# A change to a kernel

A Trainium2 kernel in raw Bass. Each change is traced through the code before it is run; then its result is given, and at the end why.

## The inputs

From the reference program:

~~~python
D_MODEL = 1024
BATCH = 1
SEQ = 512
DEPTH = 1
N_META = 16
BLOCK = 128
WINDOW = 128
PAD_FRONT = BLOCK - N_META
ATTN_HEADS = 8
ATTN_KV_HEADS = 2
HEAD_DIM = 64
ROPE_THETA = 10000.0
ATTN_Q_W = ATTN_HEADS * HEAD_DIM
ATTN_KV_W = ATTN_KV_HEADS * HEAD_DIM
GLA_HEADS = 4
GLA_KEY_DIM = 64
GLA_VAL_DIM = 128
GLA_K_W = GLA_HEADS * GLA_KEY_DIM
GLA_V_W = GLA_HEADS * GLA_VAL_DIM
GLA_GATE_RANK = 16
GLA_GATE_NORM = 16.0
GLA_CHUNK = 64
N_GROUPS = 4
EXPERTS_PER_GROUP = 8
EXPERT_TOP_K = 2
EXPERT_FF = 256
NORM_EPS = 1e-6
MASK_VALUE = -1e30
IN_WIDTHS = (ATTN_Q_W, ATTN_KV_W, ATTN_KV_W,
             GLA_K_W, GLA_K_W, GLA_V_W, GLA_V_W,
             GLA_GATE_RANK,
             D_MODEL, D_MODEL)
IN_TOTAL = sum(IN_WIDTHS)
kernel_name = "hybrid_swa_sink_gla_hmoe_meta"
_drawn_inputs = setup_inputs
def setup_inputs(seed: int = 0) -> dict:
    key = jax.random.key(seed)
    ks = jax.random.split(key, 20)
    f32 = jnp.float32
    def nrm(k, shape, scale):
        return jax.random.normal(k, shape, f32) * scale
    L = DEPTH
    E = EXPERTS_PER_GROUP
    return {
        "x": nrm(ks[0], (BATCH, SEQ, D_MODEL), 1.0),
        "meta_tokens": nrm(ks[1], (N_META, D_MODEL), 1.0),
        "norm1_w": 1.0 + nrm(ks[2], (L, D_MODEL), 0.02),
        "w_in": nrm(ks[3], (L, D_MODEL, IN_TOTAL), D_MODEL ** -0.5),
        "q_norm_w": 1.0 + nrm(ks[4], (L, HEAD_DIM), 0.02),
        "k_norm_w": 1.0 + nrm(ks[5], (L, HEAD_DIM), 0.02),
        "attn_sinks": nrm(ks[6], (L, ATTN_HEADS), 0.5),
        "gla_gate_up": nrm(ks[7], (L, GLA_GATE_RANK, GLA_K_W), GLA_GATE_RANK ** -0.5),
        "gla_gate_bias": nrm(ks[8], (L, GLA_K_W), 0.02),
        "gla_norm_w": 1.0 + nrm(ks[9], (L, GLA_VAL_DIM), 0.02),
        "w_attn_branch": nrm(ks[10], (L, ATTN_Q_W, D_MODEL), ATTN_Q_W ** -0.5),
        "w_gla_branch": nrm(ks[11], (L, GLA_V_W, D_MODEL), GLA_V_W ** -0.5),
        "w_out": nrm(ks[12], (L, D_MODEL, D_MODEL), D_MODEL ** -0.5),
        "norm2_w": 1.0 + nrm(ks[13], (L, D_MODEL), 0.02),
        "router_group": nrm(ks[14], (L, D_MODEL, N_GROUPS), D_MODEL ** -0.5),
        "router_expert": nrm(ks[15], (L, N_GROUPS, D_MODEL, E), D_MODEL ** -0.5),
        "expert_w_gate": nrm(ks[16], (L, N_GROUPS, E, D_MODEL, EXPERT_FF), D_MODEL ** -0.5),
        "expert_w_up": nrm(ks[17], (L, N_GROUPS, E, D_MODEL, EXPERT_FF), D_MODEL ** -0.5),
        "expert_w_down": nrm(ks[18], (L, N_GROUPS, E, EXPERT_FF, D_MODEL), EXPERT_FF ** -0.5),
    }
def setup_inputs(seed=0):
    import zlib
    import numpy as np
    out = dict(_drawn_inputs(seed))
    spreads = {}
    factors = {'q_norm_w': 8.0,
     'k_norm_w': 7.59,
     'attn_sinks': 8.0,
     'gla_gate_bias': 7.129,
     'gla_norm_w': 3.216,
     'norm2_w': 2.89}
    for name, (base, spread) in spreads.items():
        noise = np.random.default_rng([zlib.crc32(name.encode()), seed]).standard_normal(out[name].shape)
        drawn = base * np.exp(spread * noise) if base else spread * noise
        out[name] = __import__('jax').numpy.asarray(drawn.astype(out[name].dtype))
    for name, factor in factors.items():
        out[name] = (out[name] * factor).astype(out[name].dtype)
    return out
~~~

## The kernel

This version passes the check below. Parts that the changes do not touch are left out, as marked.

~~~python
from contextlib import ExitStack
import numpy as np
import concourse.bass as bass
from concourse import mybir
F32 = mybir.dt.float32
F32R = mybir.dt.float32r
BF16 = mybir.dt.bfloat16
U32 = mybir.dt.uint32
I32 = mybir.dt.int32
ALU = mybir.AluOpType
ACT = mybir.ActivationFunctionType
AX = mybir.AxisListType
D = 1024
T = 512
P = 128
NB = T // P
KT = D // P
NM = 16
XC = NM + T
HQ, HKV, DH = 8, 2, 64
# ... lines 21 to 23 left out
RANK = 16
NG, EPG, FF = 4, 8, 256
NE = NG * EPG
EPS = 1e-6
SCALE = DH ** -0.5
NEG = -1e30
CW = 256
# ... lines 31 to 36 stand in the diff
ROWS_BANKS = (0, 1, 2, 3)
W_BANKS = (4, 7)
OH_BANK = (5, 6)
SCATTER_BANKS = (4, 7, 5, 6)
LAST_BANKS = (0, 1, 2, 3, 4, 5, 6, 7)
QA, KA, QG, KG, VG, RG, GD, GA, GG = 0, 512, 768, 1024, 1280, 1792, 2304, 2320, 3344
LOGITS = 2 * NG + NE
WO = 22
# ... lines 45 to 51 left out
def shape_tables():
# ... lines 53 to 59 left out
    own = np.where(j <= i, 0.0, NEG)
# ... lines 61 to 79 left out
class Banks:
# ... lines 81 to 85 left out
    def take(self, pe, family, name):
        ring = self.families[family]
        b = ring[self.turn[family] % len(ring)]
        self.turn[family] += 1
        if self.uses[b]:
            pe.wait_ge(self.free[b], self.uses[b])
        self.uses[b] += 1
        self.where[name] = (b, self.uses[b])
        return self.tiles[b]
    def done(self, name):
        return self.full[self.where[name][0]]
    def filled(self, name):
        b, n = self.where[name]
        return self.full[b], n
    def get(self, name):
        return self.tiles[self.where[name][0]]
    def read(self, name):
        return self.free[self.where[name][0]]
# ... lines 104 to 106 left out
def weight_chunks():
    out = [("gd", GD, RANK, KT), ("qg", QG, CW, KT), ("kg", KG, CW, KT), ("vg", VG, CW, KT), ("vg", VG + CW, CW, KT),
           ("kva", KA, CW, KT), ("qa", QA, CW, KT), ("qa", QA + CW, CW, KT), ("rg", RG, CW, KT), ("rg", RG + CW, CW, KT)]
    for q in range(4):
        out += [("ga", GA + q * CW, CW, KT), ("gg", GG + q * CW, CW, KT)]
    for half in range(2):
        out += [("wg", half * 512, 512, 4), ("wa", half * 512, 512, 4)]
    out += [("wo", q * CW, CW, KT) for q in range(4)]
# ... lines 115 to 119 left out
def split_buffer(c):
    return c % 2 if c < WO else (2, 3, 0, 1)[c - WO]
def last_unit(c):
    kind = CHUNKS[c][0]
    if kind in ("gd", "kg", "vg", "kva"):
# ... lines 125 to 132 stand in the diff
    s += [("prep", 6), ("unit", 5, 0), ("kdm",), ("unit", 5, 1), ("kd", 0), ("unit", 5, 2), ("kd", 1), ("unit", 5, 3), ("kd", 2),
          ("unit", 5, "m"), ("krope",)]
    s += [("prep", 7), ("unit", 6, 0), ("kd", 3), ("kv", -1), ("unit", 6, 1), ("kv", 0), ("unit", 6, 2), ("kv", 1), ("unit", 6, 3)]
    s += [("prep", 8)]
    for b in range(NB):
# ... lines 138 to 143 left out
    s += [("prep", 9), ("unit", 8, 0), ("attT", 0), ("kT",), ("unit", 8, 1), ("attT", 1), ("qrope", 2)]
    s += [("unit", 9, 0), ("glao", 0), ("qT", 0), ("qrope", 3), ("unit", 8, 2), ("attT", 2)]
    s += [("unit", 9, 1), ("glao", 1), ("qT", 1), ("ognorm", 0), ("unit", 8, 3), ("attT", 3), ("prep", 10)]
# ... lines 147 to 178 left out
def layer_kernel(nc, x, meta_tokens, norm1_w, w_in, q_norm_w, k_norm_w, attn_sinks, gla_gate_up, gla_gate_bias,
                 gla_norm_w, w_attn_branch, w_gla_branch, w_out, norm2_w, router_rows, norm2_rows,
                 expert_w_gate, expert_w_up, expert_w_down, table, triangle, rows_hbm, out):
    with ExitStack() as ctx:
        def sb(name, shape, dt=F32):
            return ctx.enter_context(nc.sbuf_tensor(name, shape, dt))
        def sem(name):
            return ctx.enter_context(nc.semaphore(name))
# ... lines 187 to 208 left out
        def at(name, offset, shape, dt=F32):
            size = int(np.prod(shape[1:])) * 4
            assert offset + size <= arena_size, (name, offset, size, arena_size)
            return nc.alloc_sbuf_tensor_at(name, shape, dt, offset=arena_start + offset)
        K1 = 1024
        wraw = [at(f"wraw{i}", i * 8 * K1, [P, KT * CW]) for i in range(2)]
        whi = [at(f"whi{i}", (16 + 8 * i) * K1, [P, KT * CW], F32R) for i in range(2)]
        wlo = [at(f"wlo{i}", (32 + 8 * i) * K1, [P, KT * CW], F32R) for i in range(2)]
        xhi = at("xhi", 48 * K1, [P, KT, XC], F32R)
        xlo = at("xlo", 48 * K1 + 16896, [P, KT, XC], F32R)
        G = 82 * K1
# ... lines 220 to 236 left out
        vg = at("vg", G + 32 * K1, [P, NB, 512])
# ... lines 238 to 244 left out
        Q = G + 64 * K1 + 256
        qT = at("qT", Q, [P, 4, T])
        xm = at("xm", Q, [NM, D])
        xmf = at("xmf", Q + 4 * K1, [P, KT, NM])
        Y = Q + 8 * K1
# ... lines 250 to 254 left out
        vgm = at("vgm", Y + 14 * K1, [NM, 512])
# ... lines 256 to 259 left out
        def more(name, shape, dt=F32):
            t = at(name, place[0], shape, dt)
            place[0] += (int(np.prod(shape[1:])) * (2 if dt == BF16 else 4) + 31) // 32 * 32
            return t
        v_tok = more("v_tok", [P, NB, P])
# ... lines 265 to 274 stand in the diff
        bm = more("bm", [P, 2, NM])
        kgm = at("kgm", 81 * K1, [NM, CW])
# ... lines 277 to 282 stand in the diff
        g_l = g_q1
        xj = at("xj", G + 32 * K1, [NM, D])
        reset = at("reset", Y + 16 * K1, [P, T])
        xnT = [at(f"xnT{i}", 4 * i * K1, [P, KT, P]) for i in range(2)]
# ... lines 287 to 326 left out
        banks = Banks(tiles, [sem(f"bank{i}_full") for i in range(8)], [sem(f"bank{i}_free") for i in range(8)],
                      {"unit": [0, 1, 2], "S": [3, 4], "T": [5, 6], "O": [7]})
        s_x = [sem(f"x{b}_loaded") for b in range(NB)]
        s_meta = sem("meta_loaded")
        s_early = sem("table_loaded")
        s_const = sem("constants_loaded")
# ... lines 333 to 338 stand in the diff
        s_set2 = sem("gate_rows_set")
        s_reset = sem("chunk_starts_set")
        s_sumsq = sem("x_squares_summed")
        s_mean = sem("x_means")
        s_rstd = sem("x_rstd")
        s_xr = sem("x_scaled")
        s_xhi = sem("xT_hi")
        s_xlo = sem("meta_xT_lo")
# ... lines 347 to 418 left out
                return w_gla_branch[0, :, c0:c0 + n].rearrange("(k p) n -> p k n", p=P)
            if kind == "wo":
                return w_out[0, :, c0:c0 + n].rearrange("(k p) n -> p k n", p=P)
            return w_in[0, :, c0:c0 + n].rearrange("(p k) n -> p k n", k=KT)
# ... lines 423 to 428 stand in the diff
            m = n - k
            return (m // 8, m % 8 // 2, m % 2)
        def chain(eng, s):
            count = [0]
            def link(ins):
                count[0] += 1
                ins.then_inc(s, 1)
                eng.wait_ge(s, count[0])
# ... lines 437 to 441 left out
        consts = [(cst[:, 0:P], table[:, 0:P]), (norm1_1[:, :], norm1_w), (cst[:, P:], table[:, P:]),
# ... lines 443 to 452 left out
                  (gate_up[0:RANK, :], gla_gate_up[0]), (gate_up[RANK:RANK + 1, :], gla_gate_bias),
                  (norm2_r[:, :], norm2_rows), (router[:, :, :], router_rows),
                  (k_tok[:, 0, :], triangle)]
# ... lines 456 to 459 left out
        def _(pe):
            def mm3(ps, lhi, llo, rhi, rlo, kt):
                for k in range(kt):
                    nc.tensor.matmul(ps, lhi(k), rhi(k), start=(k == 0), stop=False)
# ... lines 464 to 469 stand in the diff
            def first_outputs():
                pair = []
                for c in (WO, WO + 1):
                    pe.wait_ge(s_lo, c + 1)
                    ps = banks.take(pe, "unit", ("unit", c, 0))
                    pair.append((ps, w_view(whi[split_buffer(c)], c), w_view(wlo[split_buffer(c)], c)))
                for ks in (range(KT - 1), (KT - 1,)):
                    for ps, wh, wl in pair:
                        for k in ks:
                            pe.wait_ge(s_mhi, k + 1)
                            nc.tensor.matmul(ps[:, 0:CW], mhi[:, k, 0:P], wh[:, k, :], start=(k == 0), stop=False)
                            nc.tensor.matmul(ps[:, 0:CW], mhi[:, k, 0:P], wl[:, k, :], start=False, stop=False)
                    for i, (ps, wh, wl) in enumerate(pair):
                        for k in ks:
                            pe.wait_ge(s_mlo, k + 1)
                            last = nc.tensor.matmul(ps[:, 0:CW], mlo[:, k, 0:P], wh[:, k, :], start=False, stop=(k == KT - 1))
# ... lines 486 to 492 stand in the diff
                    for half in range(2):
                        ps = banks.take(pe, "unit", ("norm1", half))
                        nc.tensor.matmul(ps[:, :], ones[0:1, :].bitcast(F32), norm1_1[:, half * 512:(half + 1) * 512],
                                         start=True, stop=True).then_inc(banks.done(("norm1", half)), 1)
                    for b in range(NB):
                        pe.wait_ge(s_xr, b + 1)
                        for half in range(2):
                            ps = banks.take(pe, "unit", ("xT", b, half))
                            for k in range(4):
                                src = xr[:, b, :].rearrange("p (c k) -> p k c", k=KT)[:, 4 * half + k, :]
                                last = nc.tensor.transpose(ps[:, k * P:(k + 1) * P], src, ident)
                            last.then_inc(banks.done(("xT", b, half)), 1)
                elif kind == "xm" and step[1] == 1:
                    pe.wait_ge(s_xr, NB + 1)
                    ps = banks.take(pe, "T", "xmT")
                    for k in range(KT):
                        src = xm[:, :].rearrange("p (c k) -> p k c", k=KT)[:, k, :]
                        last = nc.tensor.transpose(ps[:, k * NM:(k + 1) * NM], src, ident[0:NM, 0:NM])
                    last.then_inc(banks.done("xmT"), 1)
                elif kind == "unit":
                    _, c, u = step
                    name, c0, n, kt = CHUNKS[c]
                    if c in (WO, WO + 1) and u == 0:
# ... lines 516 to 540 stand in the diff
                                pe.wait_ge(*banks.emptied(("ogT" if name == "wg" else "oT", b)))
                        ih, il = (oghi, oglo) if name == "wg" else (ohi, olo)
                        ps = banks.take(pe, "unit", step)
                        last = mm3(ps[:, :], cols(wh, u * P, (u + 1) * P), cols(wl, u * P, (u + 1) * P),
                                   cols(ih, 0, T), cols(il, 0, T), 4)
                    else:
                        ps = banks.take(pe, "unit", step)
                        last = mm3(ps[:, 0:n], cols(mhi, u * P, (u + 1) * P), cols(mlo, u * P, (u + 1) * P),
                                   cols(wh, 0, n), cols(wl, 0, n), KT)
                    last.then_inc(banks.done(step), 1)
                elif kind == "gates":
# ... lines 552 to 554 left out
                    ps = banks.take(pe, "unit", ("z", j))
# ... lines 556 to 686 left out
                elif kind in ("oT", "ogT"):
# ... lines 688 to 692 left out
                    src = o_tok[:, :] if kind == "oT" else rgs[:, b, :]
# ... lines 694 to 881 left out
        def _(sp):
            def load_w(c):
                if c >= 2:
                    sp.wait_ge(s_lo, c - 1)
                sp.dma_start(w_view(wraw[c % 2], c), w_source(c)).then_inc(s_w[c % 2], 16)
# ... lines 887 to 892 left out
            sp.dma_start(xm[:, :], meta_tokens).then_inc(s_meta, 16)
            for dst, src in consts[EARLY_DMAS:]:
                sp.dma_start(dst, src).then_inc(s_const, 16)
            for c in range(2, NCHUNK):
                load_w(c)
            def load(pair, s, gate_up, slots=(0, 1)):
                for j in slots:
                    e = pair * 2 + j
                    for i, w in ((0, expert_w_gate), (1, expert_w_up)) if gate_up else ((2, expert_w_down),):
                        src = w[0].rearrange("g e a n -> (g e) a n")[bass.ds(e, 1), :, :]
                        src = src.rearrange("o (p k) n -> p (o k) n", p=P) if gate_up else \
                            src.rearrange("o (k p) n -> p (o k) n", p=P)
                        sp.dma_start(we[s][j][i][:, :, :], src).then_inc((s_wgu if gate_up else s_wd)[s], 16)
# ... lines 906 to 939 left out
        def _(act):
            link = chain(act, s_act)
            for dst, src in consts[:EARLY_DMAS]:
                act.dma_start(dst, src).then_inc(s_early, 16)
            norms = [0]
            def squares(src, rows, width):
# ... lines 946 to 948 left out
                nc.scalar.activation(n_sq[0:rows, 0:width], src, ACT.Square).then_inc(s_square, 1)
# ... lines 950 to 954 left out
            for step in SCHEDULE:
                kind = step[0]
                if kind in ("prep", "hi"):
                    c = step[1]
# ... lines 959 to 967 stand in the diff
                    squares(k_tok[:, :, :].rearrange("p b c -> p (b c)"), P, NB * P)
                    squares(km[:, 0:P], NM, P)
                elif kind == "qrope":
                    b = step[1]
# ... lines 972 to 978 left out
                elif kind == "xT":
                    act.wait_ge(s_set, 1)
                    nc.scalar.activation(rstd[:, 15:16], stat[:, 15:16], ACT.Square)
                    for half in range(2):
                        act.wait_ge(*banks.filled(("norm1", half)))
                        nc.scalar.activation(norm1_b[:, half * 512:(half + 1) * 512], banks.get(("norm1", half))[:, :],
                                             ACT.Copy).then_inc(banks.read(("norm1", half)), 1)
# ... lines 986 to 989 left out
                    for b in range(NB):
                        for half in range(2):
                            act.wait_ge(*banks.filled(("xT", b, half)))
                            nc.scalar.activation(xhi[:, 4 * half:4 * half + 4, NM + b * P:NM + (b + 1) * P],
                                                 banks.get(("xT", b, half))[:, :].rearrange("p (k t) -> p k t", k=4),
                                                 ACT.Copy).then_inc(s_xhi, 1)
                elif kind == "xm" and step[1] == 0:
                    act.wait_ge(s_meta, 16)
                    nc.scalar.activation(xj[:, :], xm[:, :], ACT.Square,
# ... lines 999 to 1005 stand in the diff
                    if name == "wa":
                        j = c0 // P + u
                        act.wait_ge(s_mer, j + 1)
                        nc.scalar.activation(mhi[:, j, :], sig_a[:, j, :], ACT.Copy).then_inc(s_mhi, 1)
                        continue
                    if name == "vg" and c == 4 or name == "qa" and c == 7 or name in ("wg", "wo"):
                        continue
                    if name in ("ga", "gg") and (c, u) == (10, 0):
                        act.wait_ge(*banks.filled(("glao", NB - 1)))
                    if (c, u) == (11, 0):
                        act.wait_ge(s_ogn, NB)
                    act.wait_ge(*banks.filled(step))
# ... lines 1018 to 1039 stand in the diff
                        o = (c - 8) * CW
                        nc.scalar.activation(rgs[:, u, o:o + CW], ps[:, 0:CW], ACT.Exp, scale=-1.0).then_inc(s_re, 1)
                    else:
                        j = (c - 10) // 2 * 2 + u
                        dst = sig_a if name == "ga" else sig_g
                        nc.scalar.activation(dst[:, j, :], ps[:, :], ACT.Exp, scale=-1.0).then_inc(banks.read(step), 1)
                elif kind == "z":
                    act.wait_ge(s_const, (CONST_DMAS - EARLY_DMAS) * 16)
                    for j in range(3):
                        act.wait_ge(*banks.emptied(("z", j) if j < 2 else "zm"))
                        dst, src = (g_l[:, j, :], g_d[:, j, :]) if j < 2 else (lm[:, :, :], zm[:, :, :])
                        link(nc.scalar.activation(dst, src, ACT.Exp, scale=-1.0))
                    for j in range(3):
                        dst = g_l[:, j, :] if j < 2 else lm[:, :, :]
                        nc.scalar.activation(dst, dst, ACT.Ln, bias=1.0).then_inc(s_l, 1)
# ... lines 1055 to 1065 left out
                elif kind == "glao":
                    b = step[1]
                    act.wait_ge(*banks.filled(step))
                    nc.scalar.activation(og[b][:, :], banks.get(step)[:, :], ACT.Copy).then_inc(banks.read(step), 1)
                elif kind == "kT":
                    act.wait_ge(*banks.filled("kT"))
                    nc.scalar.activation(kT[:, NM:XC], banks.get("kT")[:, :], ACT.Copy).then_inc(banks.read("kT"), 1)
                    act.wait_ge(*banks.filled("kTm"))
                    nc.scalar.activation(kT[:, 0:NM], banks.get("kTm")[:, 0:NM], ACT.Copy).then_inc(banks.read("kTm"), 1)
                elif kind == "qT":
                    b = step[1]
                    act.wait_ge(*banks.filled(step))
                    ps = banks.get(step)[:, :].rearrange("p (i t) -> p i t", i=4)
                    nc.scalar.activation(qT[:, :, b * P:(b + 1) * P], ps, ACT.Copy).then_inc(banks.read(step), 1)
# ... lines 1080 to 1091 left out
                elif kind == "PT":
                    _, b, i = step
                    name = ("PT", b, i, 0)
                    act.wait_ge(*banks.filled(name))
# ... lines 1096 to 1100 left out
                    nc.scalar.activation(ptm[0][:, :], ps[0:NM, 256:384], ACT.Copy).then_inc(banks.read(name), 1)
                elif kind in ("oT", "ogT"):
                    b = step[1]
                    act.wait_ge(*banks.filled(step))
                    dst, s = (ohi, s_ohi) if kind == "oT" else (oghi, s_oghi)
                    ps = banks.get(step)[:, :].rearrange("p (j t) -> p j t", j=4)
                    nc.scalar.activation(dst[:, :, b * P:(b + 1) * P], ps, ACT.Copy).then_inc(s, 1)
                elif kind == "hT":
                    n = step[1]
                    q, b = n % 4, n // 4
                    if n in (0, 3):
                        act.wait_ge(s_lo, WO + (3 if n == 0 else 4))
                    if q == 0 and b >= 2:
                        act.wait_ge(*banks.filled(("logits", b - 2)))
                    act.wait_ge(*banks.filled(step))
                    nc.scalar.activation(xnT[b % 2][:, 2 * q:2 * q + 2, :], banks.get(step)[:, 0:CW].rearrange("p (k t) -> p k t", k=2),
                                         ACT.Copy).then_inc(banks.read(step), 1)
# ... lines 1118 to 1121 left out
                    if n == 4 * NB - 1:
                        nc.scalar.activation(ident_b[:, :], ident, ACT.Copy).then_inc(s_ident, 1)
# ... lines 1124 to 1136 left out
            def onehot_out(j, m):
                for s in range(2):
                    act.wait_ge(s_ohTm[s], m + 1)
                    nc.scalar.activation(onehotT[j % 3][s][:, :, :].rearrange("p b t -> p (b t)"), flipped[s],
                                         ACT.Copy).then_inc(s_ohT[s], 1)
# ... lines 1142 to 1144 left out
            with act.Fori(0, rounds) as r:
                def hidden_out(s, n):
                    act.wait_ge(s_hTm[s], n + 1)
                    nc.scalar.activation(hT[s][:, :, :].rearrange("p f t -> p (f t)"),
                                         tiles[H_BANK[s]][:, 0:2 * P], ACT.Copy).then_inc(s_hT[s], 1)
                for i in range(BODIES):
# ... lines 1151 to 1163 left out
                    for s in range(2):
                        act.wait_ge(s_down[s], n + 1)
                        for half in range(2):
                            nc.scalar.activation(y_hi[s][:, half * 512:(half + 1) * 512],
                                                 tiles[DOWN_BANKS[s][half]][:, :], ACT.Copy).then_inc(s_yhi[s], 1)
        @block.vector
        def _(dve):
            link = chain(dve, s_dve)
            norms = [0]
            def norm_mean(src, rows, groups, width):
# ... lines 1174 to 1176 left out
                dve.wait_ge(s_square, norms[0])
                if norms[0] > 2:
                    dve.wait_ge(s_norm, norms[0] - 2)
                link(nc.vector.tensor_reduce(mean, src, AX.X, ALU.add))
                nc.vector.tensor_scalar(mean, mean, 1.0 / width, EPS,
# ... lines 1182 to 1187 stand in the diff
            def bc(t, shape, axis=2):
                return t.unsqueeze(axis).to_broadcast(shape)
            def first_of(n, limit, hits, count, out):
                link(nc.vector.tensor_tensor_scan(count, ones[:, 0:n].bitcast(F32), hits, 0.0, ALU.mult, ALU.add))
                link(nc.vector.scalar_tensor_tensor(out, count, limit, hits, ALU.is_le, ALU.mult))
            def weigh(b):
                dve.wait_ge(s_rexp, 2 * b + 2)
                link(nc.vector.scalar_tensor_tensor(b1[:, b, 10:11], b1[:, b, 9:10], 1.0, b1[:, b, 8:9], ALU.add, ALU.mult))
# ... lines 1196 to 1199 left out
                link(nc.vector.scalar_tensor_tensor(e_tmp[:, b, :], second[:, b, :], b1[:, b, 11:12], in_group[:, b, :],
                                                    ALU.mult, ALU.add))
# ... lines 1202 to 1204 left out
                link(nc.vector.tensor_tensor(rest, weight, parts[:, :, :, 0], ALU.subtract))
                link(nc.vector.tensor_copy(parts[:, :, :, 1], rest))
                nc.vector.tensor_tensor(parts[:, :, :, 2], rest, parts[:, :, :, 1], ALU.subtract).then_inc(s_info, 1)
            def row_number(j, m, s):
# ... lines 1209 to 1211 left out
                nc.vector.tensor_scalar(row_block[:, s:s + 1], slots[:, 0:1], 2.0 * T, None, ALU.add).then_inc(s_block[s], 1)
                dve.wait_ge(s_block[s], m + 1)
                nc.vector.tensor_tensor(row_no[:, 2 * j + s:2 * j + s + 1], slots[:, 1:2], row_block[:, s:s + 1],
                                        ALU.add).then_inc(s_idx[s], 1)
            for step in SCHEDULE:
# ... lines 1217 to 1225 stand in the diff
                    for b in range(NB):
                        for ahead in (0, 1) if b == 0 else (b + 1,):
                            if ahead < NB:
                                dve.wait_ge(s_sumsq, ahead + 1)
                                nc.vector.tensor_scalar(stat[:, ahead:ahead + 1], stat[:, ahead:ahead + 1], 1.0 / D, EPS,
                                                        ALU.mult, ALU.add).then_inc(s_mean, 1)
# ... lines 1232 to 1234 left out
                    for b in range(NB):
                        for half in range(2):
                            dve.wait_ge(s_xhi, 2 * b + half + 1)
                            cols_ = slice(NM + b * P, NM + (b + 1) * P)
                            nc.vector.tensor_tensor(xlo[:, 4 * half:4 * half + 4, cols_],
                                                    banks.get(("xT", b, half))[:, :].rearrange("p (k t) -> p k t", k=4),
                                                    xhi[:, 4 * half:4 * half + 4, cols_].bitcast(F32), ALU.subtract)\
                                .then_inc(banks.read(("xT", b, half)), 1)
                elif kind == "xm" and step[1] == 0:
                    dve.wait_ge(s_sumsq, NB + 1)
                    nc.vector.tensor_scalar(stat[0:NM, NB:NB + 1], stat[0:NM, NB:NB + 1], 1.0 / D, EPS,
                                            ALU.mult, ALU.add).then_inc(s_mean, 1)
                    dve.wait_ge(s_rstd, NB + 1)
                    nc.vector.tensor_scalar(xm[:, :], xm[:, :], rstd[0:NM, NB:NB + 1], None, ALU.mult).then_inc(s_xr, 1)
                elif kind == "xm":
                    dve.wait_ge(s_const, (CONST_DMAS - EARLY_DMAS) * 16)
                    dve.wait_ge(*banks.filled("xmT"))
                    ps = banks.get("xmT")[:, 0:KT * NM].rearrange("p (k m) -> p k m", k=KT)
# ... lines 1253 to 1267 stand in the diff
                    elif name == "rg":
                        dve.wait_ge(s_re, RG_ORDER.index((c, u)) + 1)
                        r = rgs[:, u, (c - 8) * CW:(c - 7) * CW]
                        link(nc.vector.tensor_scalar(r, r, 1.0, None, ALU.add))
                        link(nc.vector.reciprocal(r, r))
                        nc.vector.tensor_tensor(r, banks.get(step)[:, 0:CW], r, ALU.mult).then_inc(banks.read(step), 1)
                    elif name in ("wa", "wg"):
# ... lines 1275 to 1277 left out
                        dve.wait_ge(*banks.filled(step))
                        nc.vector.tensor_tensor(t, banks.get(step)[:, :], t, ALU.mult).then_inc(banks.read(step), 1)
                        if name == "wa":
                            dve.wait_ge(*banks.emptied(step))
                            dve.wait_ge(*banks.emptied(("unit", c - 1, u)))
                            nc.vector.tensor_tensor(t, t, sig_g[:, j, :], ALU.add).then_inc(s_mer, 1)
                            dve.wait_ge(s_mhi, j + 1)
                            nc.vector.tensor_tensor(mlo[:, j, :], t, mhi[:, j, :].bitcast(F32), ALU.subtract).then_inc(s_mlo, 1)
                    elif name == "wo":
                        dve.wait_ge(*banks.filled(step))
                        nc.vector.tensor_tensor(h[:, u, c0:c0 + n], banks.get(step)[:, 0:n], h[:, u, c0:c0 + n],
                                                ALU.add).then_inc(banks.read(step), 1)
                elif kind == "z":
                    dve.wait_ge(s_const, (CONST_DMAS - EARLY_DMAS) * 16)
                    nc.vector.tensor_scalar(nsinks[:, :], sinks[:, :], -1.0, None, ALU.mult).then_inc(s_set, 1)
                    for j in range(2):
                        dve.wait_ge(*banks.filled(("z", j)))
                        ps = banks.get(("z", j))
                        link(nc.vector.tensor_single_scalar(g_q3[:, j, :], ps[:, :], 0.0, ALU.min))
                        nc.vector.scalar_tensor_tensor(g_d[:, j, :], g_q3[:, j, :], -2.0, ps[:, :], ALU.mult, ALU.add)\
                            .then_inc(banks.read(("z", j)), 1)
                    dve.wait_ge(*banks.filled("zm"))
# ... lines 1300 to 1302 left out
                    nc.vector.scalar_tensor_tensor(zf, bf, -2.0, ps, ALU.mult, ALU.add).then_inc(banks.read("zm"), 1)
# ... lines 1304 to 1316 left out
                    nc.vector.tensor_tensor(dv, bv, bv[:, :, GC // 2:GC // 2 + 1].to_broadcast(full), ALU.subtract).then_inc(s_diff, 1)
                    nc.vector.tensor_tensor(k4, bv[:, :, GC - 1:GC].to_broadcast(full), bv, ALU.subtract).then_inc(s_diff, 1)
                    nc.vector.tensor_tensor(lm[:, :, :], zm[:, :, NM - 1:NM].to_broadcast([P, 2, NM]), zm[:, :, :],
                                            ALU.subtract).then_inc(s_diff, 1)
# ... lines 1321 to 1327 left out
                elif kind == "attT":
                    b = step[1]
                    dve.wait_ge(*banks.filled(step))
                    if b >= 2:
                        dve.wait_ge(*banks.filled(("glao", b - 2)))
                    nc.vector.tensor_tensor(att[b % 2][:, :, :], banks.get(step)[:, :].rearrange("p (h i) -> p h i", h=GH),
                                            C("att_mask").unsqueeze(1).to_broadcast([P, GH, P]), ALU.mult)\
                        .then_inc(banks.read(step), 1)
                elif kind == "kdm":
                    dve.wait_ge(*banks.filled("kdm"))
                    dve.wait_ge(*banks.emptied(("unit", 2, "m")))
                    nc.vector.tensor_tensor(kdm[:, :], banks.get("kdm")[0:NM, 0:CW], kgm[:, :], ALU.mult).then_inc(banks.read("kdm"), 1)
                elif kind == "kd":
                    dve.wait_ge(*banks.filled(step))
                    nc.vector.tensor_copy(kd[:, step[1], :], banks.get(step)[:, 0:CW]).then_inc(banks.read(step), 1)
                elif kind == "kv":
                    c = step[1]
                    dve.wait_ge(*banks.filled(step))
                    ps = banks.get(step)
                    if c < 0:
                        nc.vector.tensor_copy(st[:, 0, :, :], ps[:, 0:2 * GV].rearrange("p (j v) -> p j v", j=2))\
                            .then_inc(banks.read(step), 1)
                    else:
# ... lines 1351 to 1356 left out
                        last.then_inc(banks.read(step), 1)
# ... lines 1358 to 1371 left out
                elif kind == "S":
# ... lines 1373 to 1375 left out
                    for j in range(2):
# ... lines 1377 to 1381 left out
                        dve.wait_ge(*banks.filled(name))
                        if n >= 4:
                            dve.wait_ge(*banks.filled(("PT",) + head_before(n, 4)))
                        nc.vector.tensor_tensor_reduce(out=prob[n % 4][:, c0:272], in0=banks.get(name)[:, c0:272],
                                                       in1=C("mask")[:, c0:272], scale=1.0, scalar=-3.0e38,
                                                       op0=ALU.add, op1=ALU.max, accum_out=st_[:, 0, :])\
                            .then_inc(banks.read(name), 1)
# ... lines 1389 to 1391 left out
                elif kind == "PT":
                    _, b, i = step
                    name = ("PT", b, i, 1)
                    dve.wait_ge(*banks.filled(name))
# ... lines 1396 to 1400 left out
                    nc.vector.tensor_copy(ptm[1][:, :], ps[0:NM, 256:384]).then_inc(banks.read(name), 1)
                elif kind == "onorm":
# ... lines 1403 to 1408 left out
                    if b:
                        dve.wait_ge(*banks.filled(("oT", b - 1)))
                    nc.vector.tensor_tensor(o_tok[:, :].rearrange("p (h d) -> p h d", d=DH),
                                            banks.get(("PV", b))[:, :].rearrange("p (h d) -> p h d", d=DH),
                                            st_[:, 4, :].unsqueeze(2).to_broadcast([P, HQ, DH]), ALU.mult)\
                        .then_inc(banks.read(("PV", b)), 1)
                elif kind in ("oT", "ogT"):
                    b = step[1]
                    dst, hi, s = (olo, ohi, s_ohi) if kind == "oT" else (oglo, oghi, s_oghi)
# ... lines 1418 to 1421 left out
                    nc.vector.tensor_tensor(dst[:, :, cb], banks.get(step)[:, :].rearrange("p (j t) -> p j t", j=4),
                                            hi[:, :, cb].bitcast(F32), ALU.subtract).then_inc(banks.read(step), 1)
                elif kind == "rstd":
# ... lines 1425 to 1427 left out
                    nc.vector.tensor_scalar(b1[:, b, 4:5], b1[:, b, 4:5], 1.0 / D, EPS, ALU.mult, ALU.add).then_inc(s_m2, 1)
                elif kind == "route":
# ... lines 1430 to 1435 left out
                    dve.wait_ge(*banks.filled(("logits", b)))
                    nc.vector.tensor_tensor(logits[:, b, :], banks.get(("logits", b))[:, 0:LOGITS], C("pad"),
                                            ALU.add).then_inc(banks.read(("logits", b)), 1)
# ... lines 1439 to 1449 left out
                    nc.vector.scalar_tensor_tensor(chosen[:, b, :], in_group[:, b, :], best[:, b, 1:2], second[:, b, :],
                                                   ALU.is_gt, ALU.add).then_inc(s_choice, 1)
                    dve.wait_ge(s_r2, b + 1)
                    link(nc.vector.tensor_scalar(b1[:, b, 6:7], group_max[:, b, 0:1], b1[:, b, 5:6], -1.0, ALU.mult, ALU.mult))
                    nc.vector.tensor_tensor(b1[:, b, 7:8], best[:, b, 1:2], best[:, b, 0:1], ALU.subtract).then_inc(s_rdiff, 1)
# ... lines 1455 to 1464 left out
            nc.vector.scalar_tensor_tensor(rank[:, :, :], ps[:, 0:NB * NE].rearrange("p (b e) -> p b e", e=NE), 1.0,
                                           chosen[:, :, :].bitcast(F32), ALU.add, ALU.mult).then_inc(s_rank, 1)
# ... lines 1467 to 1474 left out
            nc.vector.tensor_scalar(rounds_i[:, :], n_round[:, 1:2], 1.0, None, ALU.add).then_inc(s_rounds, 1)
# ... lines 1476 to 1479 left out
            with dve.Fori(0, rounds) as r:
# ... lines 1481 to 1507 left out
                for i in range(BODIES):
# ... lines 1509 to 1524 left out
                    elif i + 3 == BODIES:
                        for s in range(2):
                            dve.wait_ge(s_ohTm[s], r * BODIES + BODIES)
                        nc.vector.tensor_scalar(rank[:, :, :], rank[:, :, :], -float(SLOT), None, ALU.add).then_inc(s_rank, 1)
# ... lines 1529 to 1540 left out
                    for u in range(8):
# ... lines 1542 to 1548 left out
                        nc.vector.tensor_tensor(h[:, b, cols_], h[:, b, cols_], tiles[bank][:, :],
                                                ALU.add).then_inc(s_add[u % 4], 1)
        @block.gpsimd
        def _(pool):
# ... lines 1553 to 1563 left out
            def rope(x_, cosw, sinw, xn, t, dst, rows, groups, done, count):
# ... lines 1565 to 1570 left out
                tt(dst, xn, t, ALU.add).then_inc(done, 1)
                pool.wait_ge(done, count)
            nc.gpsimd.memset(gdT[:, :], 1.0).then_inc(s_set2, 1)
# ... lines 1574 to 1576 left out
            for step in SCHEDULE:
# ... lines 1578 to 1583 left out
                elif kind == "xm" and step[1] == 0:
# ... lines 1585 to 1593 left out
                    tt(tri_r[:, :], k_tok[:, 0, :], k_tok[:, 0, :]).then_inc(s_tri, 1)
                    tt(router[:, :, :], router[:, :, :], norm2_r[:, :].unsqueeze(2).to_broadcast([P, KT, LOGITS])).then_inc(s_router, 1)
                elif kind == "krope":
# ... lines 1597 to 1609 left out
                    tt(v, xn, t, ALU.add).then_inc(s_krope, 1)
# ... lines 1611 to 1642 left out
            def gather(j, s, m):
                pool.wait_ge(s_idx[s], m + 1)
                tt(pause[:, 1 + s:2 + s], pause[:, 0:1], pause[:, 0:1], ALU.add).then_inc(s_seen[s], 1)
# ... lines 1646 to 1697 left out
~~~

## The check

Each version is built for the chip and then run in the instruction-level simulator with its race detector on. The run must end, and the outputs must be finite and agree with the reference within bounds. A version can fail by a data race, a semaphore race, a deadlock, NaN or inf, wrong values, a read of memory that it has not written, or a refusal by the build. The simulator fills memory that was never written with NaN and refuses most reads of bytes that still belong to an earlier tile.

## Change 1, to the kernel above

~~~diff
--- before.py
+++ after.py
@@ -31,6 +31,9 @@
 SLOT = 64
 PAIRS = NE // 2
 BODIES = PAIRS // 2
+PART = 32
+PARTS = (0, 2, 3, 5)
+PACK = PART + NM
 GU_BANK = (0, 1)
 H_BANK = (2, 3)
 DOWN_BANKS = ((4, 5), (6, 7))
@@ -125,8 +128,8 @@
         return ("unit", c, "m")
     return ("unit", c, 1 if kind in ("qg", "ga", "gg") else 3)
 def schedule():
-    s = [("xT",), ("prep", 0), ("xm", 0), ("prep", 1)]
-    s += [("unit", 0, 0), ("xm", 1), ("unit", 1, 0), ("unit", 0, "m"), ("prep", 2), ("unit", 1, 1), ("gates", 0)]
+    s = [("xT",), ("prep", 0), ("prep", 1), ("xm", 0)]
+    s += [("unit", 0, 0), ("unit", 1, 0), ("xm", 1), ("prep", 2), ("unit", 1, 1), ("unit", 0, "m"), ("gates", 0)]
     s += [("prep", 3), ("unit", 2, 0), ("gates", 1), ("z",), ("unit", 2, 1), ("unit", 2, "m")]
     s += [("prep", 4)] + [("unit", 3, 0), ("decay",)] + [("unit", 3, u) for u in (1, 2, 3, "m")]
     s += [("prep", 5)] + [("unit", 4, u) for u in (0, 1, 2, 3, "m")]
@@ -265,10 +268,10 @@
         pt = [at(f"pt{i}", place[0] + K1 * i, [P, 256]) for i in range(2)]
         k_tok = more("k_tok", [P, NB, P])
         o_tok = at("o_tok", place[0], [P, 512])
-        km = more("km", [NM, CW])
+        kvm = more("kvm", [NM, CW])
+        km, vm = kvm[:, 0:P], kvm[:, P:2 * P]
         kdm = more("kdm", [NM, CW])
         krm = more("krm", [NM, P])
-        vm = more("vm", [NM, P])
         kT = more("kT", [P, XC])
         zm = more("zm", [P, 2, NM])
         lm = more("lm", [P, 2, NM])
@@ -277,6 +280,9 @@
         dec = more("dec", [P, 2 * NCH])
         tabm = more("tabm", [NM, 2, DH])
         att_stat = more("att_stat", [P, 2, 5, HQ])
+        xpm = more("xpm", [P, KT, PACK], F32R)
+        gdp = at("gdp", G + 40 * K1, [P, KT, PACK], F32R)
+        gd_hi, gd_lo, xm_hi, xm_lo = (t[:, :, a:a + NM] for t in (gdp, xpm) for a in (0, PART))
         norm1_b = at("norm1_b", G + 24 * K1, [P, D])
         norm1_1 = at("norm1_1", G + 28 * K1, [1, D])
         gdT = at("gdT", G + 64 * K1 + 256 + 4 * K1 + 512, [RANK + 1, XC])
@@ -333,6 +339,9 @@
         s_w = [sem(f"weights{i}_loaded") for i in range(2)]
         s_hi = sem("weights_hi")
         s_lo = sem("weights_lo")
+        s_half_hi = sem("first_columns_hi")
+        s_half_lo = sem("first_columns_lo")
+        s_part = sem("first_parts_copied")
         s_ones = sem("ones_set")
         s_out = sem("out_stored")
         s_set = sem("constants_set")
@@ -423,6 +432,8 @@
         def w_view(t, c):
             kind, c0, n, kt = CHUNKS[c]
             return t[:, 0:kt * n].rearrange("p (k n) -> p k n", k=kt)
+        def split(t, c, own):
+            return own if c == 0 else w_view(t[split_buffer(c)], c)
         def q_heads(b, g):
             return q_tok[:, b, :].rearrange("p (i g d) -> p g i d", g=2, d=DH)[:, g, :, :]
         def head_before(n, k):
@@ -464,6 +475,11 @@
                     nc.tensor.matmul(ps, lhi(k), rlo(k), start=False, stop=False)
                     last = nc.tensor.matmul(ps, llo(k), rhi(k), start=False, stop=(k == kt - 1))
                 return last
+            def mm_packed(ps, packed, rhi, rlo):
+                for k in range(KT):
+                    nc.tensor.matmul(ps, packed[:, k, :], rhi(k), start=(k == 0), stop=False)
+                    last = nc.tensor.matmul(ps, packed[:, k, :], rlo(k), start=False, stop=(k == KT - 1))
+                return last
             link = chain(pe, s_pe)
             def cols(t, a, b):
                 return lambda k: t[:, k, a:b]
@@ -486,7 +502,7 @@
                         if ks[-1] == KT - 1:
                             last.then_inc(banks.done(("unit", WO + i, 0)), 1)
             pe.wait_ge(s_early, EARLY_DMAS * 16)
-            pe.wait_ge(s_ones, 1)
+            pe.wait_ge(s_ones, 3)
             for step in SCHEDULE:
                 kind = step[0]
                 if kind == "xT":
@@ -516,25 +532,36 @@
                         if c == WO:
                             first_outputs()
                         continue
-                    if u == 0:
+                    if c == 1 and u == 0:
+                        pe.wait_ge(s_half_lo, 1)
+                    elif c == 1 and u == 1 or u == 0:
                         pe.wait_ge(s_lo, c + 1)
                     if c == 0 and u == 0:
                         for b, half in ((2, 1), (3, 0), (3, 1)):
                             pe.wait_ge(*banks.emptied(("xT", b, half)))
                     if c == 0 and u == "m":
                         pe.wait_ge(s_xlo, 1)
-                    wh, wl = w_view(whi[split_buffer(c)], c), w_view(wlo[split_buffer(c)], c)
+                    wh, wl = split(whi, c, gd_hi), split(wlo, c, gd_lo)
                     meta = u == "m"
-                    xa, xb = (0, NM) if meta else (NM, XC)
-                    if name in ("qg", "gd", "ga", "gg") or name == "kg" and not meta:
+                    xa, xb = NM, XC
+                    if name == "gd" and not meta:
                         ps = banks.take(pe, "unit", step)
-                        a, b = (0, RANK) if name == "gd" else (u * P, (u + 1) * P)
-                        last = mm3(ps[0:b - a, 0:xb - xa], cols(wh, a, b), cols(wl, a, b),
-                                   cols(xhi, xa, xb), cols(xlo, xa, xb), KT)
-                    elif name in ("vg", "kva", "qa", "rg", "kg"):
+                        last = mm_packed(ps[0:PACK, 0:T], gdp, cols(xhi, xa, xb), cols(xlo, xa, xb))
+                    elif name == "gd":
                         ps = banks.take(pe, "unit", step)
-                        a, b = (0, NM) if meta else (NM + u * P, NM + (u + 1) * P)
-                        last = mm3(ps[0:b - a, 0:n], cols(xhi, a, b), cols(xlo, a, b), cols(wh, 0, n), cols(wl, 0, n), KT)
+                        last = mm3(ps[0:RANK, 0:NM], cols(gd_hi, 0, RANK), cols(gd_lo, 0, RANK),
+                                   cols(xm_hi, 0, NM), cols(xm_lo, 0, NM), KT)
+                    elif meta:
+                        ps = banks.take(pe, "unit", step)
+                        last = mm_packed(ps[0:PACK, 0:n], xpm, cols(wh, 0, n), cols(wl, 0, n))
+                    elif name in ("qg", "ga", "gg", "kg"):
+                        ps = banks.take(pe, "unit", step)
+                        a, b = u * P, (u + 1) * P
+                        last = mm3(ps[:, :], cols(wh, a, b), cols(wl, a, b), cols(xhi, xa, xb), cols(xlo, xa, xb), KT)
+                    elif name in ("vg", "kva", "qa", "rg"):
+                        ps = banks.take(pe, "unit", step)
+                        a, b = NM + u * P, NM + (u + 1) * P
+                        last = mm3(ps[:, 0:n], cols(xhi, a, b), cols(xlo, a, b), cols(wh, 0, n), cols(wl, 0, n), KT)
                     elif name in ("wa", "wg"):
                         if u == 0 and c0 == 0:
                             for b in range(NB):
@@ -959,9 +986,13 @@
                     act.wait_ge(s_w[c % 2], 16 * (c // 2 + 1))
                     if c >= WO + 2:
                         act.wait_ge(*banks.filled(last_unit(c - 4)))
-                    elif 2 <= c < WO:
+                    elif 3 <= c < WO:
                         act.wait_ge(*banks.filled(last_unit(c - 2)))
-                    nc.scalar.activation(w_view(whi[split_buffer(c)], c), w_view(wraw[c % 2], c), ACT.Copy).then_inc(s_hi, 1)
+                    wh, raw = split(whi, c, gd_hi), w_view(wraw[c % 2], c)
+                    if c == 1:
+                        nc.scalar.activation(wh[:, :, 0:P], raw[:, :, 0:P], ACT.Copy).then_inc(s_half_hi, 1)
+                        wh, raw = wh[:, :, P:CW], raw[:, :, P:CW]
+                    nc.scalar.activation(wh, raw, ACT.Copy).then_inc(s_hi, 1)
                 elif kind == "krope":
                     for u in (0, 1, 2, 3, "m"):
                         act.wait_ge(*banks.emptied(("unit", 5, u)))
@@ -999,7 +1030,7 @@
                                          accum_out=stat[0:NM, NB:NB + 1]).then_inc(s_sumsq, 1)
                 elif kind == "xm":
                     act.wait_ge(*banks.emptied("xmT"))
-                    nc.scalar.activation(xhi[:, :, 0:NM], xmf[:, :, :], ACT.Copy).then_inc(s_xhi, 1)
+                    nc.scalar.activation(xm_hi, xmf[:, :, :], ACT.Copy).then_inc(s_xhi, 1)
                 elif kind == "unit":
                     _, c, u = step
                     name, c0, n, kt = CHUNKS[c]
@@ -1018,22 +1049,26 @@
                     ps = banks.get(step)
                     if name == "gd":
                         act.wait_ge(s_set2, 1)
-                        dst, src = (gdT[0:RANK, NM:XC], ps[0:RANK, :]) if u == 0 else (gdT[0:RANK, 0:NM], ps[0:RANK, 0:NM])
-                        nc.scalar.activation(dst, src, ACT.Copy).then_inc(banks.read(step), 1)
+                        if u == 0:
+                            nc.scalar.activation(gdT[0:RANK, NM:XC], ps[0:RANK, :], ACT.Copy).then_inc(s_part, 1)
+                        else:
+                            nc.scalar.activation(gdT[0:RANK, 0:NM], ps[0:RANK, 0:NM], ACT.Copy).then_inc(banks.read(step), 1)
                     elif name == "qg":
                         nc.scalar.activation(g_q[:, u, :], ps[:, :], ACT.Copy, scale=GK ** -0.5).then_inc(banks.read(step), 1)
                     elif name == "kg" and u != "m":
                         nc.scalar.activation(g_k[:, u, :], ps[:, :], ACT.Copy).then_inc(banks.read(step), 1)
                     elif name == "kg":
-                        nc.scalar.activation(kgm[:, :], ps[0:NM, 0:CW], ACT.Copy).then_inc(banks.read(step), 1)
+                        nc.scalar.activation(kgm[:, :], ps[0:NM, 0:CW], ACT.Copy).then_inc(s_part, 1)
+                    elif name == "vg" and u == "m":
+                        nc.scalar.activation(vgm[:, 0:CW], ps[0:NM, 0:CW], ACT.Copy).then_inc(s_part, 1)
                     elif name == "vg":
-                        dst = vgm[:, 0:CW] if u == "m" else vg[:, u, 0:CW]
-                        nc.scalar.activation(dst, ps[0:NM if u == "m" else P, 0:CW], ACT.Copy).then_inc(banks.read(step), 1)
+                        nc.scalar.activation(vg[:, u, 0:CW], ps[:, 0:CW], ACT.Copy).then_inc(banks.read(step), 1)
+                    elif name == "kva" and u == "m":
+                        nc.scalar.activation(kvm[:, :], ps[0:NM, 0:CW], ACT.Copy).then_inc(s_part, 1)
                     elif name == "kva":
                         act.wait_ge(s_tri, 1)
-                        kd_, vd_, r = (km[:, 0:P], vm[:, :], NM) if u == "m" else (k_tok[:, u, :], v_tok[:, u, :], P)
-                        nc.scalar.activation(kd_, ps[0:r, 0:P], ACT.Copy)
-                        nc.scalar.activation(vd_, ps[0:r, P:2 * P], ACT.Copy).then_inc(banks.read(step), 1)
+                        nc.scalar.activation(k_tok[:, u, :], ps[:, 0:P], ACT.Copy)
+                        nc.scalar.activation(v_tok[:, u, :], ps[:, P:2 * P], ACT.Copy).then_inc(banks.read(step), 1)
                     elif name == "qa":
                         nc.scalar.activation(q_heads(u, 0), ps[:, 0:CW].rearrange("p (i d) -> p i d", d=DH), ACT.Copy).then_inc(banks.read(step), 1)
                     elif name == "rg":
@@ -1182,6 +1217,8 @@
                                         ALU.mult, ALU.add).then_inc(s_mean2, 1)
             nc.vector.memset(stat[:, :], 1.0).then_inc(s_set, 1)
             nc.vector.memset(ones[:, :].bitcast(F32), 1.0).then_inc(s_ones, 1)
+            for t in (gdp, xpm):
+                nc.vector.memset(t[:, :, NM:PART].bitcast(F32), 0.0).then_inc(s_ones, 1)
             nc.vector.memset(minus_half[:, :], -0.5).then_inc(s_set, 1)
             def tt(o, a, b, op):
                 return link(nc.vector.tensor_tensor(o, a, b, op))
@@ -1217,9 +1254,14 @@
                 kind = step[0]
                 if kind in ("prep", "lo"):
                     c = step[1]
+                    wl, raw, wh = split(wlo, c, gd_lo), w_view(wraw[c % 2], c), split(whi, c, gd_hi)
+                    if c == 1:
+                        dve.wait_ge(s_half_hi, 1)
+                        nc.vector.tensor_tensor(wl[:, :, 0:P], raw[:, :, 0:P], wh[:, :, 0:P].bitcast(F32),
+                                                ALU.subtract).then_inc(s_half_lo, 1)
+                        wl, raw, wh = wl[:, :, P:CW], raw[:, :, P:CW], wh[:, :, P:CW]
                     dve.wait_ge(s_hi, c + 1)
-                    nc.vector.tensor_tensor(w_view(wlo[split_buffer(c)], c), w_view(wraw[c % 2], c),
-                                            w_view(whi[split_buffer(c)], c).bitcast(F32), ALU.subtract).then_inc(s_lo, 1)
+                    nc.vector.tensor_tensor(wl, raw, wh.bitcast(F32), ALU.subtract).then_inc(s_lo, 1)
                 elif kind == "xT":
                     for half in range(2):
                         dve.wait_ge(*banks.emptied(("norm1", half)))
@@ -1253,15 +1295,23 @@
                     nc.vector.tensor_tensor(xmf[:, :, :], ps, norm1[:, :].unsqueeze(2).to_broadcast([P, KT, NM]),
                                             ALU.mult).then_inc(banks.read("xmT"), 1)
                     dve.wait_ge(s_xhi, 2 * NB + 1)
-                    nc.vector.tensor_tensor(xlo[:, :, 0:NM], xmf[:, :, :], xhi[:, :, 0:NM].bitcast(F32),
-                                            ALU.subtract).then_inc(s_xlo, 1)
+                    nc.vector.tensor_tensor(xm_lo, xmf[:, :, :], xm_hi.bitcast(F32), ALU.subtract).then_inc(s_xlo, 1)
                 elif kind == "unit":
                     _, c, u = step
                     name, c0, n, kt = CHUNKS[c]
-                    if name == "vg" and c == 4:
+                    if u == "m" and name != "gd" or (c, u) == (0, 0):
+                        ps = banks.get(step)
+                        dst = {0: gdT[0:RANK, NM:XC], 2: kgm[:, :], 3: vgm[:, 0:CW], 4: vgm[:, CW:2 * CW], 5: kvm[:, :]}[c]
+                        width = T if c == 0 else CW
+                        if c == 4:
+                            dve.wait_ge(*banks.filled(step))
+                            link(nc.vector.tensor_copy(dst, ps[0:NM, 0:width]))
+                        else:
+                            dve.wait_ge(s_part, PARTS.index(c) + 1)
+                        nc.vector.tensor_tensor(dst, dst, ps[PART:PACK, 0:width], ALU.add).then_inc(banks.read(step), 1)
+                    elif name == "vg" and c == 4:
                         dve.wait_ge(*banks.filled(step))
-                        dst = vgm[:, CW:2 * CW] if u == "m" else vg[:, u, CW:2 * CW]
-                        nc.vector.tensor_copy(dst, banks.get(step)[0:NM if u == "m" else P, 0:CW]).then_inc(banks.read(step), 1)
+                        nc.vector.tensor_copy(vg[:, u, CW:2 * CW], banks.get(step)[:, 0:CW]).then_inc(banks.read(step), 1)
                     elif name == "qa" and c == 7:
                         dve.wait_ge(*banks.filled(step))
                         nc.vector.tensor_copy(q_heads(u, 1), banks.get(step)[:, 0:CW].rearrange("p (i d) -> p i d", d=DH)).then_inc(banks.read(step), 1)
~~~

### Trace

1. Hunks in order.
- Constants PART=32, PARTS=(0,2,3,5), PACK=48.
- Schedule: `prep 1` before `xm 0`; `xm 1` after `unit 1,0`; `unit 0,m` after `unit 1,1`.
- `kvm` [16,256] holds `km` and `vm`; the separate `vm` goes.
- New `xpm` (through `more`) and `gdp` (at G+40K), [128,8,48] F32R, with four slices.
- Semaphores `s_half_hi`, `s_half_lo`, `s_part`.
- `split` picks the slices for chunk 0; `mm_packed` is added.
- PE waits `s_ones` 3; unit waits and products are reworked.
- ACT prep: chunk 1 in two halves; the wait for c=2 is dropped.
- ACT `xm 1` writes `xm_hi`; ACT unit evacuations signal `s_part`.
- DVE zeroes the gaps, splits chunk 1 and adds partitions 32:48.

2. Are the slices mapped rightly? The nested generator runs gdp/0, gdp/32, xpm/0, xpm/32, matching `gd_hi, gd_lo, xm_hi, xm_lo`. Each is [128,8,16]. Chunk 0's raw view is `[:, 0:128]` as [128,8,16], so the shapes agree.

3. Is the packed product right? For each k, the 48 stationary columns are hi 0..15, zero 16..31 and lo 32..47. Two matmuls stream rhi and rlo. Rows 0..15 get hi*(rhi+rlo); rows 32..47 get lo*(rhi+rlo). Their sum is the old three products plus lo*lo, which is tiny and more accurate. Start is set only at k=0 on the first matmul, and stop is on the last rlo matmul. The output is [48,512] or [48,256] fp32, at most one bank.

4. Who writes gap columns 16..31? `for t in (gdp, xpm)` memsets them, each adding 1 to `s_ones`, after the ones memset. All three are on DVE, so the total is 3, and PE waits `pe.wait_ge(s_ones, 3)` before any step. An omitted waiter asking for 1 would still be met by the first memset.

5. Does anything still read `xhi[:, :, 0:NM]`, now unwritten? The printed unit branches use NM..XC (`xa, xb = NM, XC`) or NM+u*P. Meta units use `xpm`, and the gd meta unit uses `xm_hi`/`xm_lo`. No printed reader remains.

6. Is `xpm` ready before use? ACT `xm 1` writes hi and raises `s_xhi` to 9. DVE waits `2 * NB + 1` = 9, writes lo and raises `s_xlo`. PE waits `s_xlo` 1 at `unit 0,m`, later than `xm 1` in the schedule. The first packed meta unit, `unit 2,m`, is later on PE again.

7. Can chunk 1's halves race? ACT writes whi[1] columns 0:128 per k and signals `s_half_hi`; DVE waits for that, writes wlo[1] columns 0:128 and signals `s_half_lo`. PE `unit 1,0` waits `s_half_lo` 1 and uses only columns 0:128, so the concurrent ACT and DVE writes of 128:256 are disjoint. `unit 1,1` parses as `c == 1 and u == 1 or u == 0`, so it waits `s_lo` 2. The counts stay one `s_hi` and one `s_lo` per chunk. Refill of wraw[1] by chunk 3 waits `s_lo` 2, raised by DVE's second half; VectorE is strict FIFO, and the first half precedes it.

8. Why may prep 2 drop its wait? Chunk 0 no longer occupies whi[0] or wlo[0]; all its readers use gdp. ACT reaches prep 2 after every xT bank was filled and after `emptied("xmT")`. Prep 3 still waits `last_unit(1)` = unit 1,1, already scheduled. whi[1] and wlo[1] are thus protected.

9. Do bank counts balance? The unit ring takes norm1 twice and xT eight times, so unit 0,0 is take 10 on bank 1, unit 1,0 bank 2, unit 1,1 bank 0 and unit 0,m bank 1. That last take needs unit 0,0's release. ACT no longer releases it; DVE's add does, once. For meta c=2,3,5 ACT adds to `s_part` and DVE releases. For c=4 ACT continues past, and DVE copies, links and releases. For 0,m ACT alone releases, as DVE's condition excludes gd. One release per use holds for these units.

10. Are `s_part` values right? ACT raises it at 0,0; 2,m; 3,m; 5,m, giving 1,2,3,4. `PARTS.index(c)+1` gives the same four. DVE reads the bank only afterwards, so ACT and DVE reads of one bank are ordered. The dst read-modify-write follows ACT's completed write too.

11. Does the new order deadlock? DVE runs prep 0, prep 1, xm 0, unit 0,0, xm 1. Its wait for `s_part` 1 needs ACT unit 0,0, which needs PE unit 0,0, which needs `s_lo` 1 and the xT releases, all earlier on DVE. ACT prep 1 needs wraw[1], loaded without a `s_lo` wait. ACT xm 1 waits for DVE's xmT release; DVE gets there after unit 0,0, while PE issues the transpose after unit 1,0, whose `s_half_lo` is already coming. A middle case, 3,m: DVE waits on ACT's copy, and no printed ACT unit copy before it waits on DVE's later steps. At 5,m ACT copies first, and krope then waits for the release.

12. Is DVE's add legal? It has one SBUF input and the output at partition 0, and one PSUM input at partition 32, 16 partitions, fp32. The Trainium skill's VectorE page puts the quadrant hazard on two SBUF inputs; here only one is in SBUF. Its PSUM page allows at most one PSUM tensor input, which holds. Width 512 matches gdT's NM:XC; 256 matches kgm, half of vgm, and kvm.

13. Do consumers wait for the later DVE add? kdm waits `emptied(("unit", 2, "m"))`. Krope on ACT waits emptied for unit 5 including m, before the squares of km. The gates, kv and PV waits on PE are left out, so they cannot be checked here. `emptied` would now cover the add.

14. Placement. vg ends at G+40K exactly, where gdp takes 1536 bytes; xj and norm1 lie below. xmf ends at Q+4K+512, where gdT starts. The tenants at G+40K in the omitted lines are unknown; an early one there would clash with the gap memset. `more` grows by 1536 for xpm less 512 for vm, 1024 net, with the end not printed.

15. Forecast: every printed wait, count and shape closes. The riskiest new access is DVE's add into gdT from bank rows 32:48, closed by `dve.wait_ge(s_part, PARTS.index(c) + 1)` and its sole bank release. The residue is gdp's place and the hidden waits on vgm and vm. A pass is expected.

Verdict before the run: it passes the check (chance of passing: 79 in 100).

### Result

The version read memory that it had not written, or went out of bounds.

~~~text
RuntimeError: Attempt to read data for sbuf tensor kvm_108 (id: 81) accessed memory that's potentially conflicting with
  - o_tok_107 (line 215, 
~~~

## Trying a fix

The message, cut after its first conflict, says that a read of `kvm` touched bytes which `o_tok` also holds. `o_tok` sits at `place[0]` without advancing it, so its 2048 bytes cover whatever `more` hands out next. Before the change that was `km` and `kdm`, 1024 bytes each; `vm` lay 512 bytes past the end of `o_tok`, after `krm`. The change made `vm` columns 128 to 255 of `kvm`, bytes 512 to 1023 of `o_tok`. DVE writes `o_tok` at each block's onorm; a later block's PV likely still reads the meta values in `vm`. `kvm` needs bytes outside `o_tok`. `xpm` can take the place under it: its last printed reader is unit 5,m. With `kdm` it gives 1024 + 1536 bytes, so `kvm` stays one tile and the total does not grow.

~~~diff
--- before.py
+++ after.py
@@ -269,7 +269,8 @@
         k_tok = more("k_tok", [P, NB, P])
         o_tok = at("o_tok", place[0], [P, 512])
+        kdm = more("kdm", [NM, CW])
+        xpm = more("xpm", [P, KT, PACK], F32R)
         kvm = more("kvm", [NM, CW])
         km, vm = kvm[:, 0:P], kvm[:, P:2 * P]
-        kdm = more("kdm", [NM, CW])
         krm = more("krm", [NM, P])
         kT = more("kT", [P, XC])
@@ -281,5 +282,4 @@
         tabm = more("tabm", [NM, 2, DH])
         att_stat = more("att_stat", [P, 2, 5, HQ])
-        xpm = more("xpm", [P, KT, PACK], F32R)
         gdp = at("gdp", G + 40 * K1, [P, KT, PACK], F32R)
         gd_hi, gd_lo, xm_hi, xm_lo = (t[:, :, a:a + NM] for t in (gdp, xpm) for a in (0, PART))
~~~

`kvm` now starts 2560 bytes after the start of `o_tok`, which is 2048 long, so onorm cannot touch `km` or `vm`. `kdm` and `xpm` are overwritten only after PV of block 0, when their PE readers have finished. The space total and all semaphore counts stay as they were. `kT` and its neighbours move up by 1536 bytes, which matters only if a left-out tile is placed over them. Later blocks and the expert part have not been seen to run. Chance of passing: 84 in 100.

The patched version passed the check.

The run confirms the placement: `kvm` starts 2560 bytes after the start of `o_tok`, 512 past its end. It does not show which left-out line made the read; the try's PV of a later block is a guess, marked as likely. The patched version, not run on a chip, cures the fault. No wait is added and no part of the change is given up. That no left-out line reads `kdm` or `xpm` after the first `onorm` rests on the passing run, not on printed code. The last 512 bytes of `xpm` stay outside `o_tok`, and the printed code shows no other place to mend.

## Why change 1 failed

The rule that decides: a tile laid with `at` at `place[0]` reserves nothing, so it and whatever `more` gives out next on its bytes must not be in use at the same time; here, what lies beneath `o_tok` must be dead before the first write to it. It comes from the printed helper, where only `more` advances `place[0]`. Before the change, place alone protected `vm`; no printed wait did.

On a chip (not run), columns 128 to 255 of `o_tok` would replace `vm` on partitions 0 to 15, and later blocks would likely use wrong meta values.

The trace in hindsight. Step 14 failed. Its count "1536 for xpm less 512 for vm, 1024 net" is right, but it looked for clashes only around `gdp` and between `xmf` and `gdT`. It never laid out what follows `o_tok`, although step 1 had recorded that "`kvm` [16,256] holds `km` and `vm`". The total says nothing of which tile moved under another.

The diff context prints `o_tok = at("o_tok", place[0], [P, 512])` directly above the new `kvm`, so the overlay could be added up by reading. The printed `onorm` write for each `b` was the warning that `vm` might be needed after a write to `o_tok`; the lines that would settle it are left out.

Step 15 was also wrong to forecast a pass and to call DVE's add into `gdT` the riskiest new access. Its residue about "hidden waits on vgm and vm" aims at ordering, and a wait for the DVE add cannot protect bytes that a later write to `o_tok` replaces. The bank and `s_part` counts in steps 9 and 10 hold.

To carry over. When a change merges or moves buffers near one placed at `place[0]` without advancing it, add up the byte offsets under that overlay before and after, and check that nothing now beneath it is in use while it is: either the tile beneath is dead before the overlay's first write, or it is first written after the overlay's last use.
